# A change to a kernel

A Trainium2 kernel in raw Bass. Each change is traced through the code before it is run; then its result is given, and at the end why.

## The inputs

From the reference program:

~~~python
D_MODEL = 1024
BATCH = 1
SEQ = 1024
DEPTH = 1
DEC_BATCH = 1
DEC_SEQ = 512
PAST_LEN = 128
N_META = 16
GRID_W = 64
HEAD_DIM = 64
NA_HEADS = 8
NA_WIDTH = NA_HEADS * HEAD_DIM
NA_MAX_KH = 8
NA_KW = 16
DIFF_HEADS = 4
DIFF_WIDTH = DIFF_HEADS * 2 * HEAD_DIM
MIX_WIDTH = NA_WIDTH + DIFF_WIDTH
PROJ_WIDTH = 3 * NA_WIDTH + 3 * DIFF_WIDTH
Q_BLOCK = 128
ROPE_THETA = 10000.0
N_EXPERTS = 16
EC_CAPACITY_FACTOR = 2
D_FF_EXPERT = 2048
RMS_EPS = 1e-6
SUBLN_EPS = 1e-5
kernel_name = 'hymba_na_diffattn_ec_encoder'
_drawn_inputs = setup_inputs
def setup_inputs(seed: int = 0) -> dict:
    key = jax.random.key(seed)
    ks = jax.random.split(key, 20)
    f32 = jnp.float32
    nrm = lambda k, shape, s: jax.random.normal(k, shape, f32) * s
    return {
        'x_prompt': nrm(ks[0], (BATCH, SEQ, D_MODEL), 1.0),
        'x_sample': nrm(ks[1], (DEC_BATCH, DEC_SEQ, D_MODEL), 1.0),
        'meta_tokens': nrm(ks[2], (N_META, D_MODEL), 1.0),
        'norm_mix': 1.0 + nrm(ks[3], (DEPTH, D_MODEL), 0.01),
        'w_in': nrm(ks[4], (DEPTH, D_MODEL, PROJ_WIDTH), D_MODEL ** -0.5),
        'na_rpb': nrm(ks[5], (DEPTH, NA_HEADS, 2 * NA_MAX_KH - 1, 2 * NA_KW - 1), 0.02),
        'na_meta_bias': nrm(ks[6], (DEPTH, NA_HEADS, N_META), 0.02),
        'lambda_q1': nrm(ks[7], (DEPTH, HEAD_DIM), 0.1),
        'lambda_k1': nrm(ks[8], (DEPTH, HEAD_DIM), 0.1),
        'lambda_q2': nrm(ks[9], (DEPTH, HEAD_DIM), 0.1),
        'lambda_k2': nrm(ks[10], (DEPTH, HEAD_DIM), 0.1),
        'diff_subln': 1.0 + nrm(ks[11], (DEPTH, 2 * HEAD_DIM), 0.01),
        'w_out': nrm(ks[12], (DEPTH, MIX_WIDTH, D_MODEL), MIX_WIDTH ** -0.5),
        'norm_ffn': 1.0 + nrm(ks[13], (DEPTH, D_MODEL), 0.01),
        'w_router': nrm(ks[14], (DEPTH, D_MODEL, N_EXPERTS), D_MODEL ** -0.5),
        'w_gate': nrm(ks[15], (DEPTH, N_EXPERTS, D_MODEL, D_FF_EXPERT), D_MODEL ** -0.5),
        'w_up': nrm(ks[16], (DEPTH, N_EXPERTS, D_MODEL, D_FF_EXPERT), D_MODEL ** -0.5),
        'w_down': nrm(ks[17], (DEPTH, N_EXPERTS, D_FF_EXPERT, D_MODEL), D_FF_EXPERT ** -0.5),
        'final_norm': 1.0 + nrm(ks[18], (D_MODEL,), 0.01),
    }
def setup_inputs(seed=0):
    import zlib
    import numpy as np
    out = dict(_drawn_inputs(seed))
    spreads = {}
    factors = {'norm_mix': 4.65,
     'na_rpb': 8.0,
     'na_meta_bias': 8.0,
     'lambda_k1': 14.103,
     'lambda_q2': 5.126,
     'lambda_k2': 8.0,
     'diff_subln': 6.807,
     'norm_ffn': 4.663,
     'final_norm': 33.461,
     'lambda_q1': 4.076}
    for name, (base, spread) in spreads.items():
        noise = np.random.default_rng([zlib.crc32(name.encode()), seed]).standard_normal(out[name].shape)
        drawn = base * np.exp(spread * noise) if base else spread * noise
        out[name] = __import__('jax').numpy.asarray(drawn.astype(out[name].dtype))
    for name, factor in factors.items():
        out[name] = (out[name] * factor).astype(out[name].dtype)
    return out
~~~

## The kernel

This version passes the check below. Parts that the changes do not touch are left out, as marked.

~~~python
from contextlib import ExitStack
import numpy as np
import concourse.bass as bass
from concourse import mybir
f32 = mybir.dt.float32
f32r = mybir.dt.float32r
u32 = mybir.dt.uint32
ALU = mybir.AluOpType
ACT = mybir.ActivationFunctionType
AX = mybir.AxisListType
P = 128
D = 1024
KD = D // P
N_META = 16
GRID_W = 64
DH = 64
NA_HEADS = 8
N_PROMPT, N_SAMPLE = 1024, 512
N_REAL = N_PROMPT + N_SAMPLE
FULL = N_REAL // P
TAIL = 2 * N_META
NTOK = N_REAL + TAIL
NT = FULL + 1
PT = N_PROMPT // P
NA_W = 512
PROJ = 3072
UNITS = 4
N_EXP = 16
D_FF = 2048
CAP_P = 2 * (N_PROMPT + N_META) // N_EXP
CAP_S = 2 * (N_SAMPLE + N_META) // N_EXP
SLOTS = CAP_P + CAP_S
HS = SLOTS // 2
KH, KW = 8, 16
# ... lines 35 to 39 left out
FCH = 256
# ... lines 41 to 44 left out
NRAW, NW = 4, 6
MIXR = 4
LEAD = 4
WIN, QW, QR = 32, 16, 8
WSTART = (0, 8, 24, 32)
KROWS = (12, 12, 8)
KCOLS = tuple(n * WIN for n in KROWS)
SLOT = sum(KCOLS) + 3 * N_META
BOFF = (0, KCOLS[0] + N_META, KCOLS[0] + KCOLS[1] + 2 * N_META)
TROWS = 32
# ... lines 55 to 60 stand in the diff
        for block in blocks:
            for kind in range(3):
                out.append((ct, kind, block))
# ... lines 64 to 69 left out
class Chain:
    def __init__(self, sem):
        self.sem, self.base, self.n, self.total = sem, 0, 0, 0
    def enter(self, i, per):
        self.per, self.base, self.n = per, self.total + i * per, 0
    def leave(self, turns):
        assert self.n == self.per, (self.n, self.per)
        self.total += turns * self.per
        self.base, self.n = self.total, 0
    def mark(self, ins):
        ins.then_inc(self.sem, 1)
        self.n += 1
    def settle(self, eng):
        eng.wait_ge(self.sem, self.base + self.n)
    def flat(self):
# ... lines 85 to 91 stand in the diff
    ROFF = 2 * KH - 1
    COFF = 2 * KW - 1
    bias_h = nc.dram_tensor("window_bias", (NA_HEADS, 3, QW, TROWS * WIN), f32, kind="Internal")
    bias_d = bias_h.ap()
    ctx = ExitStack()
    with ctx:
# ... lines 98 to 100 left out
        def at(name, shape, off, dt=f32):
# ... lines 102 to 112 left out
        R = Region(start)
        ident = R("ident", [P, P])
# ... lines 115 to 123 left out
        ms2 = R("ms2", [P, 2, 1])
        rstd = R("rstd", [P, 2, 1])
        nmax = R("nmax", [P, 2, 2])
        mx0 = R("mx0", [P, 2, 1])
# ... lines 128 to 132 left out
        idxT = R("idxT", [HS, 2, N_EXP], u32)
        gateT = R("gateT", [HS, 2, N_EXP])
# ... lines 135 to 137 left out
        rstd_d = R("rstd_d", [P, NT, UNITS])
        const_end = R.off
        R = Region(const_end)
# ... lines 141 to 166 left out
        R = Region(after_v0)
# ... lines 168 to 172 left out
        R = Region(kind_off)
# ... lines 174 to 177 left out
        R = Region(const_end)
# ... lines 179 to 183 left out
        R = Region(after_w)
        mixs = R("mixs", [P, 2, D])
        mixT_hi = R("mixT_hi", [P, 2, KD, P], f32r)
        mixT_lo = R("mixT_lo", [P, 2, KD, P], f32r)
        xr = R("xr", [P, 2, D])
        x2 = R("x2", [P, 2, D])
        xn2 = R("xn2", [P, 2, D])
# ... lines 191 to 206 stand in the diff
        w_hi = R("w_hi", [P, NW, PIECE], f32r)
        w_lo = R("w_lo", [P, NW, PIECE], f32r)
        xg = R("xg", [HS, 2, D])
        xe = R("xe", [P, KD, 2, SLOTS], f32r)
# ... lines 211 to 218 left out
        R = Region(const_end)
# ... lines 220 to 223 left out
        ps = ctx.enter_context(nc.psum_tensor("ps", [P, 8 * 512], f32))
        BANK = 512
        def sem(name):
            return ctx.enter_context(nc.semaphore(name))
# ... lines 228 to 250 left out
        wo_hi_done, wo_lo_done, mixT_hi_done = sem("wo_hi_done"), sem("wo_lo_done"), sem("mixT_hi_done")
        w_out_in, sub_ms, sub_rstd = sem("w_out_in"), sem("sub_ms"), sem("sub_rstd")
        mixs_in = [sem(f"mixs_in{b}") for b in range(2)]
        mixs_d, mT_ready, mT_evac = sem("mixs_d"), sem("mT_ready"), sem("mT_evac")
        xr_in = [sem(f"xr_in{b}") for b in range(2)]
        o_ready, x2_ready = sem("o_ready"), sem("x2_ready")
        x2_out = [sem(f"x2_out{b}") for b in range(2)]
        xn2_out = [sem(f"xn2_out{b}") for b in range(2)]
        ss2_ready, ms2_ready, rstd2_ready = sem("ss2_ready"), sem("ms2_ready"), sem("rstd2_ready")
        xn2_ready, h2_ready, h2_evac = sem("xn2_ready"), sem("h2_ready"), sem("h2_evac")
# ... lines 261 to 266 stand in the diff
        xgT_ready, xe_hi_done, xe_lo_done = sem("xgT_ready"), sem("xe_hi_done"), sem("xe_lo_done")
        gu_ready, part_done, sum_done, silu_done = sem("gu_ready"), sem("part_done"), sem("sum_done"), sem("silu_done")
        hf_done, hid_hi, hid_lo = sem("hf_done"), sem("hid_hi"), sem("hid_lo")
        dn_ready, ypart_done, yT_done, yt_ready = sem("dn_ready"), sem("ypart_done"), sem("yT_done"), sem("yt_ready")
# ... lines 271 to 273 left out
        xf_in = [sem(f"xf_in{n}") for n in range(FULL // 2)]
# ... lines 275 to 318 left out
        def key_chunks(kind, block):
            first = (0, 1, 4)[kind]
            return [4 * (first + j) + block for j in range(KCOLS[kind] // P)]
        first_of = [min(s for s, x in enumerate(NA) if x[0] == ct) for ct in range(3)] + [NS]
        def stores(slot):
# ... lines 324 to 329 stand in the diff
            row = int(np.prod(handle.shape[1:]))
            return bass.AP(tensor=handle, offset=off, ap=[[row, handle.shape[0]]] + dims)
        @block.sync
        def _(sp):
            for b in range(2):
                for done in (xn2_out[b], y_out[b]):
                    sp.sem_inc(done, CREDIT)
            sp.dma_start(ident[:, :], ident_in).then_inc(const_in, 16)
            sp.dma_start(vec[:, :], vecs).then_inc(const_in, 16)
            sp.dma_start(lam4[:, :, :], lambdas.partition_broadcast(P)).then_inc(const_in, 16)
            sp.dma_start(cos[:, :], rope[0]).then_inc(const_in, 16)
            sp.dma_start(sin[:, :], rope[1]).then_inc(const_in, 16)
            sp.dma_start(pmask[:, :], pair_mask).then_inc(const_in, 16)
# ... lines 343 to 362 left out
            CS = TROWS * WIN
            HS_ = 3 * QW * CS
# ... lines 365 to 431 left out
            for u in range(UNITS):
                for s in range(NS + 2):
# ... lines 434 to 444 left out
                    if s >= 2:
# ... lines 446 to 451 left out
                        else:
                            dst = bass.AP(tensor=mix_d.tensor, offset=first_token(kind, block) * D + u * P,
                                          ap=[[GRID_W * D, QR], [D, QW], [1, P]])
                            sp.dma_start(dst, mix[:, g % MIXR, :]).then_inc(mix_out[g % MIXR], 16)
            for u in range(UNITS):
# ... lines 457 to 460 left out
                for s in range(DS + 3):
# ... lines 462 to 465 left out
                    if 0 <= s - 2 < DS and s - 2 != FULL:
                        t, rows = DF[s - 2][:2]
                        g = df_store(u, t)
# ... lines 469 to 500 stand in the diff
                    sp.wait_ge(lo_done, PIECES * e + n + 1)
                    if n < GU:
                        c = n // 2
                        src = (w_gate, w_up)[n % 2][one, :, c * FCH:(c + 1) * FCH].rearrange("o (k p) f -> p (o k) f", p=P)
                        dst = raw[:, n % NRAW, :].rearrange("p (k f) -> p k f", f=FCH)
                    else:
                        c = n - GU
                        src = w_down[one, :, c * P:(c + 1) * P].rearrange("o (m p) n -> p (o m) n", p=P)
                        dst = raw[:, n % NRAW, :].rearrange("p (m n) -> p m n", n=P)
                    sp.dma_start(dst, src).then_inc(raw_in[n % NRAW], 16)
            sp.wait_ge(added, N_EXP + 1)
            sp.dma_start(g_fin[:, :], final_norm.partition_broadcast(P)).then_inc(g_in, 16)
# ... lines 513 to 522 left out
        def _(act):
            own = Chain(act_own)
            def copy(out, in_, scale=1.0):
                return act.activation(out, in_, ACT.Copy, scale=scale)
# ... lines 527 to 620 left out
            for u in range(UNITS):
                last = u == UNITS - 1
                for s in range(DS + 3 + last):
# ... lines 624 to 650 left out
                    if 0 <= n < DS:
                        t, rows, keep, k0, kt = DF[n]
                        act.wait_ge(df_mix, u * DS + n + 1 + CREDIT)
                        act.wait_ge(df_sq, u * DS + max(n - 1, 0) + CREDIT)
                        apart(act)
# ... lines 656 to 708 stand in the diff
                freed(act, e, n)
                copy(w_hi[:, n % NW, :], raw[:, n % NRAW, :]).then_inc(hi_done, 1)
            def hidden_hi(e, m):
                i = NF * e + m
                act.wait_ge(hf_done, i + 1)
                act.wait_ge(dn_ready, KD * e + KD)
                copy(hid[:, m, 0, :], hf[:, m % 2, :]).then_inc(hid_hi, 1)
            def xe_hi_part(turn):
                for k in range(KD):
                    act.wait_ge(xgT_ready, turn * (KD // 2) + k // 2 + 1)
                    off = (k // 2) * BANK + (k % 2) * SLOTS
                    copy(xe[:, k, 0, :], ps[:, off:off + SLOTS], vec[:, KD + k:KD + k + 1]).then_inc(xe_hi_done, 1)
# ... lines 721 to 726 left out
            def expert(e, last):
                for m in range(NF):
# ... lines 729 to 731 left out
                    src = ps[:, 2 * (m % 2) * BANK:2 * (m % 2 + 1) * BANK].rearrange("p (j n) -> p j n", j=2)
# ... lines 733 to 741 left out
                for d in range(KD):
# ... lines 743 to 749 left out
                    act.wait_ge(dn_ready, i + 1 + KD)
                    act.wait_ge(yT_done, i + CREDIT)
                    off = (4 + d % 2) * BANK + SLOTS
                    copy(y_part[:, d % 2, :], ps[:, off:off + SLOTS]).then_inc(ypart_done, 1)
                result_rows(e, 1)
            act.sem_inc(ye_a, 1)
            for n in range(LEAD):
                split_hi(0, n)
            xe_hi_part(0)
            for e in range(N_EXP):
                expert(e, e == N_EXP - 1)
            for n in range(PAIRS):
                act.wait_ge(xf_in[n], 16)
                for b in range(2):
                    act.wait_ge(rstd3, 2 * n + CREDIT)
                    act.activation(junk3[:, b, :], xf[:, 2 * n + b, :], ACT.Square,
                                   scale=D ** -0.5, accum_out=ms2[:, b, :]).then_inc(ss3, 1)
        @block.vector
        def _(dve):
            own = Chain(dve_own)
            for started in (xn_ready, h_scaled, wq_lo_done, v_evac, na_sb, na_mix, df_et_d, df_mix, y3, sum_done,
                            yT_done):
                dve.sem_inc(started, CREDIT)
            dve.memset(half_neg[:, :], -0.5).then_inc(consts_dve, 1)
            dve.memset(mask_fill[:, :], MASKED).then_inc(fill_ready, 1)
            dve.wait_ge(const_in, 16 * 6)
            for n in range(2):
                dve.tensor_tensor_reduce(out=lam4[:, 2 * n, :], in0=lam4[:, 2 * n, :], in1=lam4[:, 2 * n + 1, :],
                                         scale=1.0, scalar=0.0, op0=ALU.mult, op1=ALU.add,
# ... lines 779 to 790 left out
            def a_scale(i, bs, rows):
                for b in bs:
                    dve.wait_ge(xT_ready, 2 * i + b + 1 + CREDIT)
                    src = ps[:, 2 * b * BANK:(2 * b + 2) * BANK].rearrange("p (k r) -> p k r", r=P)
# ... lines 795 to 1001 left out
            dve.tensor_scalar(ms_d[:, :, :], ms_d[:, :, :], 1.0 / (P * keep2), SUB_EPS / keep2, ALU.mult, ALU.add).then_inc(sub_ms, 1)
            own.mark(dve.memset(aff[:, :], -1.0))
# ... lines 1004 to 1016 stand in the diff
                    src = ps[:, h * BANK:(h + 1) * BANK].rearrange("p (k r) -> p k r", r=P)
                    ks = slice(k0, k0 + KD // 2)
                    dve.scalar_tensor_tensor(out=mixT_lo[:, b, ks, 0:rows], in0=src[:, :, 0:rows],
# ... lines 1020 to 1104 stand in the diff
            def split_lo(e, n):
                e, n = (e + 1, n - PIECES) if n >= PIECES else (e, n)
                dve.wait_ge(hi_done, PIECES * e + n + 1)
                dve.tensor_tensor(w_lo[:, n % NW, :], raw[:, n % NRAW, :], w_hi[:, n % NW, :].bitcast(f32),
                                  ALU.subtract).then_inc(lo_done, 1)
            def hidden_lo(e, m):
                dve.wait_ge(hid_hi, NF * e + m + 1)
                dve.tensor_tensor(hid[:, m, 1, :], hf[:, m % 2, :], hid[:, m, 0, :].bitcast(f32),
                                  ALU.subtract).then_inc(hid_lo, 1)
# ... lines 1114 to 1126 left out
            def expert(e, last):
# ... lines 1128 to 1131 left out
                for m in range(NF):
# ... lines 1133 to 1142 left out
                    dve.tensor_tensor(hf[:, m % 2, :], sil[:, m % 2, :], gusum[:, m % 2, 1, :],
                                      ALU.mult).then_inc(hf_done, 1)
                hidden_lo(e, NF - 1)
                split_lo(e, NF - 1 + LEAD - 1)
                for d in range(KD):
# ... lines 1148 to 1153 left out
                        result_rows(e, 0)
                    dve.wait_ge(ypart_done, i + 1)
                    off = (4 + d % 2) * BANK
                    dve.tensor_tensor(yT[:, d, :], ps[:, off:off + SLOTS], y_part[:, d % 2, :],
                                      ALU.add).then_inc(yT_done, 1)
                result_rows(e, 1)
            dve.sem_inc(lo_done, NRAW)
            dve.sem_inc(sum_done, 1)
            dve.sem_inc(yT_done, 1)
            dve.sem_inc(ye_d, 1)
            for n in range(LEAD - 1):
                split_lo(0, n)
# ... lines 1166 to 1177 left out
        def _(pe):
# ... lines 1179 to 1303 left out
            for u in range(UNITS):
# ... lines 1305 to 1341 left out
                for s in range(1, DS + 1 + last):
# ... lines 1343 to 1381 left out
                        ins.then_inc(df_o, 1)
                    if not last and 0 <= s - 9 < 4:
# ... lines 1384 to 1402 stand in the diff
                    for j, (x, w) in enumerate(((mixT_hi, wo_hi), (mixT_hi, wo_lo), (mixT_lo, wo_hi))):
                        ins = pe.matmul(ps[0:rows, off:off + 512], x[:, b, k, 0:rows], w[:, k, n * 512:(n + 1) * 512],
# ... lines 1405 to 1458 stand in the diff
                    for hh in range(2):
                        off = (k // 2) * BANK + (k % 2) * SLOTS + hh * HS
                        ins = pe.transpose(ps[:, off:off + HS], xg[:, hh, k * P:(k + 1) * P], ident[0:HS, 0:HS])
# ... lines 1462 to 1499 left out
            def result_columns(e, d):
# ... lines 1501 to 1503 left out
                    pe.wait_ge(ye_d, 2 * e + d // 4 + 1)
                for hh in range(2):
                    off = (6 + hh) * BANK + (d % 4) * P
                    ins = pe.transpose(ps[0:HS, off:off + P], yT[:, d, hh * HS:(hh + 1) * HS], ident[:, :])
                if d % 4 == 3:
                    ins.then_inc(yt_ready, 1)
            pe.sem_inc(dn_ready, KD)
            gathered_to_columns(0)
            for e in range(N_EXP):
                expert(e, e == N_EXP - 1)
        @block.gpsimd
        def _(pool):
            def rsqrt(out, in_, expo):
                return pool.tensor_tensor(out, in_, expo, ALU.pow)
            for started in (rstd_ready, rstd3):
                pool.sem_inc(started, CREDIT)
            pool.wait_ge(consts_dve, 1)
            def stats(i, bs, rows, ready, src, eps_in, done):
                for b in bs:
                    pool.wait_ge(ready, 2 * i + b + 1)
                    apart(pool)
                    pool.tensor_scalar(src[0:rows, b, :], src[0:rows, b, :], RMS_EPS, None, ALU.add).then_inc(eps_in, 1)
                    pool.wait_ge(eps_in, 2 * i + b + 1)
                    rsqrt(rstd[0:rows, b, :], src[0:rows, b, :], half_neg[0:rows, 0:1]).then_inc(done, 1)
            with pool.Fori(0, PAIRS) as i:
                stats(i, (0, 1), P, ss_ready, ms, ms_ready, rstd_ready)
            stats(PAIRS, (0,), TAIL, ss_ready, ms, ms_ready, rstd_ready)
# ... lines 1531 to 1539 stand in the diff
                pool.wait_ge(xn2_out[b], full + CREDIT)
                pool.wait_ge(x2_out[b], full)
            def gather(turn):
                pool.tensor_copy(idx_gather[:, :].rearrange("p (h o) -> p h o", o=1),
                                 idxT[:, :, bass.ds(turn, 1)]).then_inc(idx_cp, 1)
                pool.wait_ge(idx_cp, turn + 1)
                apart(pool)
                for hh in range(2):
                    pool.indirect_dma_start(
                        out=xg[:, hh, :], out_offset=None, in_=h_d,
                        in_offset=bass.IndirectOffsetOnAxis(ap=idx_gather[:, hh:hh + 1], axis=0)).then_inc(gather_in, 16)
# ... lines 1551 to 1573 left out
def kernel(**inputs):
# ... lines 1575 to 1583 left out
    rope = np.stack([np.concatenate([c, c, c, c]), np.concatenate([-s, s, -s, s])]).astype(np.float32)
    ones = np.ones((P, KD // 2), np.float32)
    arrays = {
# ... lines 1587 to 1595 left out
        "lambdas": np.stack([a[f"lambda_{n}"][0] for n in ("q1", "k1", "q2", "k2")]),
        "vecs": np.concatenate([a["norm_mix"][0].reshape(KD, P).T, a["norm_ffn"][0].reshape(KD, P).T, ones,
                                np.repeat(a["diff_subln"][0][:, None], KD // 2, axis=1)], axis=1),
# ... lines 1599 to 1604 stand in the diff
    aps = [nc.dram_tensor(n, x.shape, mybir.dt.from_np(x.dtype), kind="ExternalInput").ap() for n, x in arrays.items()]
    out = nc.dram_tensor(_OUT, (N_REAL, D), f32, kind="ExternalOutput").ap()
# ... lines 1607 to 1610 left out
~~~

## The check

Each version is built for the chip and then run in the instruction-level simulator with its race detector on. The run must end, and the outputs must be finite and agree with the reference within bounds. A version can fail by a data race, a semaphore race, a deadlock, NaN or inf, wrong values, a read of memory that it has not written, or a refusal by the build. The simulator fills memory that was never written with NaN and refuses most reads of bytes that still belong to an earlier tile.

## Change 1, to the kernel above

~~~diff
--- before.py
+++ after.py
@@ -55,6 +55,11 @@
 VCH = 24
 SLOT_DMAS = 31 + 3
 CREDIT = 1
+PART = (N_PROMPT + N_META) // 2
+LANES = 80
+ROUNDS_P = -(-CAP_P // 8)
+ROUNDS_S = -(-CAP_S // 8)
+EARLY = ROUNDS_P - ROUNDS_S
 def na_steps():
     out = []
     for ct, blocks in enumerate(((0,), (1, 2), (3,))):
@@ -85,7 +90,7 @@
         self.total = self.base + self.n
         self.base, self.n = self.total, 0
 def build(nc, x_all, w_in, w_out, w_router, w_gate, w_up, w_down, rpb, meta_bias, lambdas, vecs,
-          final_norm, rope, ident_in, pair_mask, y):
+          final_norm, rope, ident_in, flip_in, pair_mask, y):
     acc_d = nc.dram_tensor("residual_rows", (NTOK, D), f32, kind="Internal").ap()
     mix_d = nc.dram_tensor("mixed_heads", (NTOK, D), f32, kind="Internal").ap()
     h_d = nc.dram_tensor("normed_rows", (NTOK, D), f32, kind="Internal").ap()
@@ -191,16 +196,20 @@
         h2T = R("h2T", [P, 2, KD, P])
         R = Region(after_h)
         aff_all = R("aff_all", [N_EXP, NTOK])
-        aff = R("aff", [48, N_PROMPT + N_META])
+        aff = R("aff", [LANES, N_SAMPLE + N_META])
         junk2 = R("junk2", [P, 2, D])
         lg_e = R("lg_e", [P, 2, N_EXP])
         lg_a = R("lg_a", [P, 2, N_EXP])
-        top_v = R("top_v", [48, 136])
-        top_i = R("top_i", [48, 136], u32)
-        top_f = R("top_f", [48, 136])
-        top_m = R("top_m", [48, 136])
-        slot_r = R("slot_r", [N_EXP, SLOTS])
-        slot_g = R("slot_g", [N_EXP, SLOTS])
+        top_v = R("top_v", [LANES, 8 * ROUNDS_P])
+        top_i = R("top_i", [LANES, 8 * ROUNDS_P], u32)
+        top_f = R("top_f", [LANES, 8 * ROUNDS_P])
+        top_m = R("top_m", [LANES, 8 * ROUNDS_P])
+        slots = R("slots", [N_EXP, 2, SLOTS])
+        rivals = R("rivals", [N_EXP, 2, CAP_P])
+        flip = R("flip", [HS, 2 * HS])
+        rivalsT = R("rivalsT", [HS, 2, 2, N_EXP])
+        wins = R("wins", [HS, 2, N_EXP])
+        rowT = R("rowT", [HS, 2, N_EXP])
         assert R.off <= after_w
         R = Region(const_end)
         raw = R("raw", [P, NRAW, PIECE])
@@ -261,6 +270,7 @@
         lg_ready, lg_max, lg_exp, lg_aff = sem("lg_ready"), sem("lg_max"), sem("lg_exp"), sem("lg_aff")
         affT_ready, affT_evac = sem("affT_ready"), sem("affT_evac")
         slots_ready, slotT_ready, idx_ready = sem("slots_ready"), sem("slotT_ready"), sem("idx_ready")
+        flip_rows, rivals_done, rivals_ready = sem("flip_rows"), sem("rivals_done"), sem("rivals_ready")
         raw_in = [sem(f"raw_in{b}") for b in range(NRAW)]
         hi_done, lo_done = sem("hi_done"), sem("lo_done")
         idx_cp, gather_in = sem("idx_cp"), sem("gather_in")
@@ -324,6 +334,10 @@
             total = df_store(UNITS - 1, NT - 1) + 1
             return (total - slot + MIXR - 1) // MIXR
         PAIRS = FULL // 2
+        def c_tile(T):
+            return FULL if T == 0 else T - 1
+        def c_rows(T):
+            return TAIL if T == 0 else P
         w_in_v = w_in.rearrange("(k p) n -> p k n", p=P)
         w_out_v = w_out.rearrange("(k p) n -> p k n", p=P)
         def bcast(handle, off, dims):
@@ -469,32 +483,31 @@
                         sp.wait_ge(df_mix, DS * u + s - 1 + CREDIT)
                         col = u * P + NA_W
                         sp.dma_start(mix_d[t * P:t * P + rows, col:col + P], mix[0:rows, g % MIXR, :]).then_inc(mix_out[g % MIXR], 16)
-            def c_loads(T, b, rows):
-                if not isinstance(T, int) or T >= 2:
+            def c_loads(T):
+                b, rows, row = T % 2, c_rows(T), c_tile(T) * P
+                if T >= 2:
                     sp.wait_ge(mT_ready, T - 1)
-                sp.dma_start(mixs[0:rows, b, :], mix_d[bass.ds(T * P, rows), :]).then_inc(mixs_in[b], 16)
-                if not isinstance(T, int) or T >= 2:
+                sp.dma_start(mixs[0:rows, b, :], mix_d[row:row + rows, :]).then_inc(mixs_in[b], 16)
+                if T >= 2:
                     sp.wait_ge(x2_ready, T - 1)
-                sp.dma_start(xr[0:rows, b, :], x_all[bass.ds(T * P, rows), :]).then_inc(xr_in[b], 16)
-            def c_stores(t, b, rows):
-                sp.wait_ge(x2_ready, t + 1)
-                sp.dma_start(acc_d[bass.ds(t * P, rows), :], x2[0:rows, b, :]).then_inc(x2_out[b], 16)
-                sp.wait_ge(xn2_ready, t + 1)
-                sp.dma_start(h_d[bass.ds(t * P, rows), :], xn2[0:rows, b, :]).then_inc(xn2_out[b], 16)
+                sp.dma_start(xr[0:rows, b, :], x_all[row:row + rows, :]).then_inc(xr_in[b], 16)
+            def c_stores(T):
+                b, rows, row = T % 2, c_rows(T), c_tile(T) * P
+                sp.wait_ge(x2_ready, T + 1)
+                sp.dma_start(acc_d[row:row + rows, :], x2[0:rows, b, :]).then_inc(x2_out[b], 16)
+                sp.wait_ge(xn2_ready, T + 1)
+                sp.dma_start(h_d[row:row + rows, :], xn2[0:rows, b, :]).then_inc(xn2_out[b], 16)
             for b in range(MIXR):
                 sp.wait_ge(mix_out[b], 16 * stores(b))
             sp.wait_ge(df_sq, DS * UNITS + CREDIT)
-            for b in range(2):
-                c_loads(b, b, P)
-            with sp.Fori(0, PAIRS - 1) as i:
-                for b in range(2):
-                    c_loads(2 * i + b + 2, b, P)
-                    c_stores(2 * i + b, b, P)
-            c_loads(FULL, 0, TAIL)
-            c_stores(FULL - 2, 0, P)
-            c_stores(FULL - 1, 1, P)
-            c_stores(FULL, 0, TAIL)
-            sp.wait_ge(lg_ready, NT)
+            for T in range(2):
+                c_loads(T)
+            sp.dma_start(flip[:, :], flip_in).then_inc(flip_rows, 16)
+            for T in range(NT):
+                if T + 2 < NT:
+                    c_loads(T + 2)
+                c_stores(T)
+            sp.wait_ge(wo_lo_done, KD)
             with sp.Fori(0, N_EXP) as e:
                 one = bass.ds(e, 1)
                 for n in range(PIECES):
@@ -656,53 +669,51 @@
                         act.activation(e_sq[0:keep, n % 2, :], mix[0:keep, df_store(u, t) % MIXR, :], ACT.Square,
                                        accum_out=ms_d[0:keep, t, u:u + 1]).then_inc(df_sq, 1)
             act.wait_ge(df_sq, DS * UNITS + CREDIT)
-            def mix_hi(T, b, rows):
+            def mix_hi(T):
+                b, rows = T % 2, c_rows(T)
                 act.wait_ge(mT_ready, T + 1)
-                if not isinstance(T, int) or T >= 2:
+                if T >= 2:
                     act.wait_ge(o_ready, T - 1)
                 for h in range(2):
                     k0 = h * KD // 2
                     src = ps[:, h * BANK:(h + 1) * BANK].rearrange("p (k r) -> p k r", r=P)
                     copy(mixT_hi[:, b, k0:k0 + KD // 2, 0:rows], src[:, :, 0:rows],
                          vec[:, 2 * KD + k0:2 * KD + k0 + 1]).then_inc(mixT_hi_done, 1)
-            def softmax_rows(t, b, rows):
-                act.wait_ge(lg_max, t + 1)
+            def softmax_rows(T):
+                b, rows, row = T % 2, c_rows(T), c_tile(T) * P
+                act.wait_ge(lg_max, T + 1)
                 act.activation(lg_e[0:rows, b, :], ps[0:rows, 6 * BANK:6 * BANK + N_EXP], ACT.Exp,
                                bias=nmax[0:rows, b, 0:1], accum_out=ssum[0:rows, b, 0:1]).then_inc(lg_exp, 1)
-                act.wait_ge(affT_ready, t + 1)
-                copy(aff_all[:, bass.ds(t * P, rows)],
+                act.wait_ge(affT_ready, T + 1)
+                copy(aff_all[:, row:row + rows],
                      ps[0:N_EXP, 6 * BANK + 128:6 * BANK + 128 + rows]).then_inc(affT_evac, 1)
-            def squares2(T, b, rows):
+            def squares2(T):
+                b, rows = T % 2, c_rows(T)
                 act.wait_ge(x2_ready, T + 1)
-                if not isinstance(T, int) or T >= 2:
+                if T >= 2:
                     act.wait_ge(rstd2_ready, T - 1)
                 act.activation(junk2[0:rows, b, :], x2[0:rows, b, :], ACT.Square,
                                scale=D ** -0.5, accum_out=ms2[0:rows, b, :]).then_inc(ss2_ready, 1)
-            def normed(T, b, rows):
+            def normed(T):
+                b, rows = T % 2, c_rows(T)
                 act.wait_ge(rstd2_ready, T + 1)
                 act.wait_ge(xn2_out[b], 8 * (T - b) + CREDIT)
-                if not isinstance(T, int) or T >= 1:
+                if T >= 1:
                     act.wait_ge(h2_ready, T - 1 + CREDIT)
                 copy(xn2[0:rows, b, :], x2[0:rows, b, :], rstd[0:rows, b, :]).then_inc(xn2_ready, 1)
-            mix_hi(0, 0, P)
-            squares2(0, 0, P)
-            mix_hi(1, 1, P)
-            normed(0, 0, P)
-            squares2(1, 1, P)
-            def c_slot(t, b, ahead):
-                if ahead:
-                    mix_hi(t + 2, b, ahead)
-                if ahead or b:
-                    normed(t + 1, 1 - b, P if ahead else TAIL)
-                softmax_rows(t, b, P if ahead or b else TAIL)
-                if ahead:
-                    squares2(t + 2, b, ahead)
-            with act.Fori(0, PAIRS - 1) as i:
-                for b in range(2):
-                    c_slot(2 * i + b, b, P)
-            c_slot(FULL - 2, 0, TAIL)
-            c_slot(FULL - 1, 1, 0)
-            c_slot(FULL, 0, 0)
+            mix_hi(0)
+            squares2(0)
+            mix_hi(1)
+            normed(0)
+            squares2(1)
+            for T in range(NT):
+                if T + 2 < NT:
+                    mix_hi(T + 2)
+                if T + 1 < NT:
+                    normed(T + 1)
+                softmax_rows(T)
+                if T + 2 < NT:
+                    squares2(T + 2)
             def split_hi(e, n):
                 e, n = (e + 1, n - PIECES) if n >= PIECES else (e, n)
                 act.wait_ge(raw_in[n % NRAW], 16 * (e * (PIECES // NRAW) + n // NRAW) + 16)
@@ -1004,13 +1015,15 @@
             own.settle(dve)
             dve.wait_ge(sub_rstd, 1)
             own.flat()
-            def heads_scaled(T, b, rows):
+            def heads_scaled(T):
+                b, rows, t = T % 2, c_rows(T), c_tile(T)
                 dve.wait_ge(mixs_in[b], 8 * (T - b) + 16)
                 heads = mixs[0:rows, b, NA_W:D].rearrange("p (h f) -> p h f", f=P)
-                dve.tensor_tensor(heads, heads, rstd_d[0:rows, bass.ds(T, 1), :]
+                dve.tensor_tensor(heads, heads, rstd_d[0:rows, t:t + 1, :]
                                   .rearrange("p o (h f) -> p (o h) f", f=1).to_broadcast([rows, UNITS, P]),
                                   ALU.mult).then_inc(mixs_d, 1)
-            def mix_lo(T, b, rows):
+            def mix_lo(T):
+                b, rows = T % 2, c_rows(T)
                 for h in range(2):
                     dve.wait_ge(mixT_hi_done, 2 * T + h + 1)
                     k0 = h * KD // 2
@@ -1020,85 +1033,115 @@
                                              scalar=vec[:, 2 * KD + k0:2 * KD + k0 + 1],
                                              in1=mixT_hi[:, b, ks, 0:rows].bitcast(f32),
                                              op0=ALU.mult, op1=ALU.subtract).then_inc(mT_evac, 1)
-            def residual(T, b, rows):
+            def residual(T):
+                b, rows = T % 2, c_rows(T)
                 dve.wait_ge(o_ready, T + 1)
                 dve.wait_ge(xr_in[b], 8 * (T - b) + 16)
-                if not isinstance(T, int) or T >= 2:
+                if T >= 2:
                     dve.wait_ge(x2_out[b], 8 * (T - b))
                     dve.wait_ge(xn2_ready, T - 1)
                 off = (2 + 2 * b) * BANK
                 dve.tensor_tensor(x2[0:rows, b, :], ps[0:rows, off:off + D], xr[0:rows, b, :],
                                   ALU.add).then_inc(x2_ready, 1)
-            def h2_columns(t, b, rows):
-                dve.wait_ge(h2_ready, t + 1 + CREDIT)
+            def h2_columns(T):
+                b, rows = T % 2, c_rows(T)
+                dve.wait_ge(h2_ready, T + 1 + CREDIT)
                 src = ps[:, 6 * BANK:8 * BANK].rearrange("p (k r) -> p k r", r=P)
                 dve.tensor_tensor(h2T[:, b, :, 0:rows], src[:, :, 0:rows],
                                   bcast(vec, KD, [[1, KD], [0, rows]]), ALU.mult).then_inc(h2_evac, 1)
-            def softmax_rows(t, b, rows):
-                dve.wait_ge(lg_ready, t + 1)
+            def softmax_rows(T):
+                b, rows = T % 2, c_rows(T)
+                dve.wait_ge(lg_ready, T + 1)
                 dve.tensor_reduce(nmax[0:rows, b, 0:1], ps[0:rows, 6 * BANK:6 * BANK + N_EXP], AX.X, ALU.max,
                                   negate=True).then_inc(lg_max, 1)
-                dve.wait_ge(lg_exp, t + 1)
+                dve.wait_ge(lg_exp, T + 1)
                 own.mark(dve.reciprocal(rec[0:rows, b, 0:1], ssum[0:rows, b, 0:1]))
                 own.settle(dve)
                 dve.tensor_scalar(lg_a[0:rows, b, :], lg_e[0:rows, b, :], rec[0:rows, b, 0:1], None,
                                   ALU.mult).then_inc(lg_aff, 1)
-            for b in range(2):
-                heads_scaled(b, b, P)
-            for b in range(2):
-                mix_lo(b, b, P)
-                residual(b, b, P)
-            heads_scaled(2, 0, P)
-            def c_slot(t, b, ahead):
-                rows = P if ahead or b else TAIL
-                h2_columns(t, b, rows)
-                if ahead:
-                    mix_lo(t + 2, b, ahead)
-                softmax_rows(t, b, rows)
-                if ahead == P:
-                    heads_scaled(t + 3, 1 - b, P)
-                if ahead:
-                    residual(t + 2, b, ahead)
-            with dve.Fori(0, PAIRS - 1) as i:
-                own.enter(i, 2)
-                for b in range(2):
-                    c_slot(2 * i + b, b, P)
-                own.leave(PAIRS - 1)
-            c_slot(FULL - 2, 0, TAIL)
-            c_slot(FULL - 1, 1, 0)
-            c_slot(FULL, 0, 0)
-            own.flat()
+            def best_eight(r, lanes):
+                own.settle(dve)
+                top = top_v[0:lanes, 8 * r:8 * r + 8]
+                own.mark(dve.max(top, aff[0:lanes, :]))
+                own.settle(dve)
+                own.mark(dve.max_index(top_i[0:lanes, 8 * r:8 * r + 8], top, aff[0:lanes, :]))
+                own.mark(dve.match_replace(aff[0:lanes, :], top, aff[0:lanes, :], -1.0))
+            def prompt_rows():
+                dve.wait_ge(affT_evac, 1 + PT + CREDIT)
+                own.mark(dve.tensor_copy(aff[0:N_EXP, 0:N_META], aff_all[:, N_REAL:N_REAL + N_META]))
+                own.mark(dve.tensor_copy(aff[0:N_EXP, N_META:PART], aff_all[:, 0:PART - N_META]))
+                own.mark(dve.tensor_copy(aff[32:32 + N_EXP, 0:PART], aff_all[:, PART - N_META:N_PROMPT]))
+            for T in range(2):
+                heads_scaled(T)
+            for T in range(2):
+                mix_lo(T)
+                residual(T)
+            heads_scaled(2)
+            for T in range(NT):
+                h2_columns(T)
+                if T + 2 < NT:
+                    mix_lo(T + 2)
+                softmax_rows(T)
+                if T + 3 < NT:
+                    heads_scaled(T + 3)
+                if T == PT + 1:
+                    prompt_rows()
+                if PT + 1 <= T < NT - 2:
+                    first = (T - PT - 1) * EARLY // 2
+                    for r in range(first, first + EARLY // 2):
+                        best_eight(r, 48)
+                if T + 2 < NT:
+                    residual(T + 2)
             dve.wait_ge(affT_evac, NT + CREDIT)
-            own.mark(dve.tensor_copy(aff[0:N_EXP, N_META:N_META + N_PROMPT], aff_all[:, 0:N_PROMPT]))
-            own.mark(dve.tensor_copy(aff[32:48, N_META:N_META + N_SAMPLE], aff_all[:, N_PROMPT:N_REAL]))
-            own.mark(dve.tensor_copy(aff[0:N_EXP, 0:N_META], aff_all[:, N_REAL:N_REAL + N_META]))
-            own.mark(dve.tensor_copy(aff[32:48, 0:N_META], aff_all[:, N_REAL + N_META:NTOK]))
+            own.mark(dve.tensor_copy(aff[64:64 + N_EXP, 0:N_META], aff_all[:, N_REAL + N_META:NTOK]))
+            own.mark(dve.tensor_copy(aff[64:64 + N_EXP, N_META:N_META + N_SAMPLE], aff_all[:, N_PROMPT:N_REAL]))
+            for r in range(EARLY, ROUNDS_P):
+                best_eight(r, LANES)
             own.settle(dve)
-            for r in range(-(-CAP_P // 8)):
-                top = top_v[:, 8 * r:8 * r + 8]
-                own.mark(dve.max(top, aff[:, :]))
-                own.settle(dve)
-                own.mark(dve.max_index(top_i[:, 8 * r:8 * r + 8], top, aff[:, :]))
-                own.mark(dve.match_replace(aff[:, :], top, aff[:, :], -1.0))
-                own.settle(dve)
             own.mark(dve.tensor_copy(top_f[:, :], top_i[:, :]))
             own.settle(dve)
-            for p0, first, meta0, cap, s0 in ((0, 0, N_REAL, CAP_P, 0), (32, N_PROMPT, N_REAL + N_META, CAP_S, CAP_P)):
+            S0 = 8 * EARLY
+            parts = ((0, 0, CAP_P, -N_META, N_REAL, slots, 0), (32, 0, CAP_P, PART - N_META, None, rivals, 0),
+                     (64, S0, CAP_S, N_PROMPT - N_META, N_REAL + N_META, slots, CAP_P))
+            for p0, t0, cap, shift, meta0, dst, s0 in parts:
                 lanes = slice(p0, p0 + N_EXP)
-                shift = first - N_META
-                own.mark(dve.tensor_scalar(top_m[lanes, 0:cap], top_f[lanes, 0:cap], float(N_META),
-                                           float(meta0 - shift), ALU.is_lt, ALU.mult))
-                own.settle(dve)
-                own.mark(dve.scalar_tensor_tensor(out=slot_r[:, s0:s0 + cap], in0=top_f[lanes, 0:cap],
-                                                  scalar=float(shift), in1=top_m[lanes, 0:cap],
-                                                  op0=ALU.add, op1=ALU.add))
-                own.mark(dve.tensor_copy(slot_g[:, s0:s0 + cap], top_v[lanes, 0:cap]))
+                if meta0 is not None:
+                    own.mark(dve.tensor_scalar(top_m[lanes, 0:cap], top_f[lanes, t0:t0 + cap], float(N_META),
+                                               float(meta0 - shift), ALU.is_lt, ALU.mult))
+            own.settle(dve)
+            for p0, t0, cap, shift, meta0, dst, s0 in parts:
+                lanes = slice(p0, p0 + N_EXP)
+                if meta0 is not None:
+                    own.mark(dve.scalar_tensor_tensor(out=dst[:, 0, s0:s0 + cap], in0=top_f[lanes, t0:t0 + cap],
+                                                      scalar=float(shift), in1=top_m[lanes, 0:cap],
+                                                      op0=ALU.add, op1=ALU.add))
+                else:
+                    own.mark(dve.tensor_scalar(dst[:, 0, s0:s0 + cap], top_f[lanes, t0:t0 + cap], float(shift), None, ALU.add))
+                own.mark(dve.tensor_copy(dst[:, 1, s0:s0 + cap], top_v[lanes, t0:t0 + cap]))
             own.settle(dve)
             dve.memset(mx0[:, 0, :], 0.0).then_inc(slots_ready, 1)
             dve.wait_ge(slotT_ready, 1)
-            for hh in range(2):
-                own.mark(dve.tensor_copy(idxT[:, hh, 0:N_EXP], ps[0:HS, hh * P:hh * P + N_EXP]))
-                own.mark(dve.tensor_copy(gateT[:, hh, 0:N_EXP], ps[0:HS, (2 + hh) * P:(2 + hh) * P + N_EXP]))
+            rest = CAP_P - HS
+            own.mark(dve.tensor_copy(rivalsT[:, 0, :, :], ps[0:HS, BANK:BANK + 2 * N_EXP].rearrange("p (n o) -> p n o", n=2)))
+            own.mark(dve.tensor_copy(rivalsT[0:rest, 1, :, :],
+                                     ps[0:rest, BANK + 2 * N_EXP:BANK + 4 * N_EXP].rearrange("p (n o) -> p n o", n=2)))
+            own.settle(dve)
+            dve.memset(mx0[:, 0, :], 0.0).then_inc(rivals_done, 1)
+            ours = ps[0:HS, 0:4 * N_EXP].rearrange("p (h n o) -> p h n o", h=2, n=2)
+            own.mark(dve.tensor_copy(gateT[:, :, :], ours[:, :, 1, :]))
+            own.mark(dve.tensor_copy(rowT[:, :, :], ours[:, :, 0, :]))
+            dve.wait_ge(rivals_ready, 1)
+            own.settle(dve)
+            theirs = ps[0:HS, 2 * BANK:2 * BANK + 4 * N_EXP].rearrange("p (h n o) -> p h n o", h=2, n=2)
+            own.mark(dve.tensor_tensor(wins[:, :, :], gateT[:, :, :], theirs[:, :, 1, :], ALU.is_ge))
+            own.mark(dve.tensor_tensor(rowT[:, :, :], rowT[:, :, :], theirs[:, :, 0, :], ALU.subtract))
+            own.settle(dve)
+            own.mark(dve.tensor_tensor(rowT[:, :, :], rowT[:, :, :], wins[:, :, :], ALU.mult))
+            own.mark(dve.tensor_tensor(gateT[:, :, :], gateT[:, :, :], theirs[:, :, 1, :], ALU.max))
+            own.settle(dve)
+            own.mark(dve.tensor_tensor(rowT[:, :, :], rowT[:, :, :], theirs[:, :, 0, :], ALU.add))
+            own.settle(dve)
+            own.mark(dve.tensor_copy(idxT[:, :, :], rowT[:, :, :]))
             own.settle(dve)
             dve.memset(mx0[:, 0, :], 0.0).then_inc(idx_ready, 1)
             own.flat()
@@ -1384,19 +1427,21 @@
                         v_rows(UNITS + u + 1, s - 9)
             pe.wait_ge(wo_lo_done, KD)
             pe.wait_ge(df_mix, DS * UNITS + CREDIT)
-            def heads_to_columns(T, b, rows):
+            def heads_to_columns(T):
+                b, rows = T % 2, c_rows(T)
                 pe.wait_ge(mixs_d, T + 1)
-                if not isinstance(T, int) or T >= 1:
+                if T >= 1:
                     pe.wait_ge(mT_evac, 2 * T)
                 if rows < P:
                     apart(pe)
                 for k in range(KD):
                     ins = pe.transpose(ps[:, k * P:k * P + rows], mixs[0:rows, b, k * P:(k + 1) * P], ident[0:rows, 0:rows])
                 ins.then_inc(mT_ready, 1)
-            def project_out(T, b, n, rows):
+            def project_out(T, n):
+                b, rows = T % 2, c_rows(T)
                 if n == 0:
                     pe.wait_ge(mT_evac, 2 * T + 2)
-                    if not isinstance(T, int) or T >= 2:
+                    if T >= 2:
                         pe.wait_ge(x2_ready, T - 1)
                 off = (2 + 2 * b + n) * BANK
                 for k in range(KD):
@@ -1405,54 +1450,62 @@
                                         start=(k == 0 and j == 0), stop=(k == KD - 1 and j == 2))
                 if n == 1:
                     ins.then_inc(o_ready, 1)
-            def h2_to_columns(t, b, rows):
-                pe.wait_ge(xn2_ready, t + 1)
-                pe.wait_ge(affT_evac, t + CREDIT)
+            def h2_to_columns(T):
+                b, rows = T % 2, c_rows(T)
+                pe.wait_ge(xn2_ready, T + 1)
+                pe.wait_ge(affT_evac, T + CREDIT)
                 if rows < P:
                     apart(pe)
                 for k in range(KD):
                     off = 6 * BANK + k * P
                     ins = pe.transpose(ps[:, off:off + rows], xn2[0:rows, b, k * P:(k + 1) * P], ident[0:rows, 0:rows])
                 ins.then_inc(h2_ready, 1)
-            def logits(t, b, rows):
-                pe.wait_ge(h2_evac, t + 1)
+            def logits(T):
+                b, rows = T % 2, c_rows(T)
+                pe.wait_ge(h2_evac, T + 1)
                 for k in range(KD):
                     ins = pe.matmul(ps[0:rows, 6 * BANK:6 * BANK + N_EXP], h2T[:, b, k, 0:rows], w_rt[:, k, :],
                                     start=(k == 0), stop=(k == KD - 1))
                 ins.then_inc(lg_ready, 1)
-            def affinities_to_columns(t, b, rows):
-                pe.wait_ge(lg_aff, t + 1)
+            def affinities_to_columns(T):
+                b, rows = T % 2, c_rows(T)
+                pe.wait_ge(lg_aff, T + 1)
                 if rows < P:
                     apart(pe)
                 pe.transpose(ps[0:N_EXP, 6 * BANK + 128:6 * BANK + 128 + rows], lg_a[0:rows, b, :],
                              ident[0:rows, 0:rows]).then_inc(affT_ready, 1)
-            for b in range(2):
-                heads_to_columns(b, b, P)
+            for T in range(2):
+                heads_to_columns(T)
                 for n in range(2):
-                    project_out(b, b, n, P)
-            def c_slot(t, b, ahead):
-                rows = P if ahead or b else TAIL
-                h2_to_columns(t, b, rows)
-                if ahead:
-                    heads_to_columns(t + 2, b, ahead)
-                logits(t, b, rows)
-                if ahead:
-                    project_out(t + 2, b, 0, ahead)
-                affinities_to_columns(t, b, rows)
-                if ahead:
-                    project_out(t + 2, b, 1, ahead)
-            with pe.Fori(0, PAIRS - 1) as i:
-                for b in range(2):
-                    c_slot(2 * i + b, b, P)
-            c_slot(FULL - 2, 0, TAIL)
-            c_slot(FULL - 1, 1, 0)
-            c_slot(FULL, 0, 0)
+                    project_out(T, n)
+            for T in range(NT):
+                h2_to_columns(T)
+                if T + 2 < NT:
+                    heads_to_columns(T + 2)
+                logits(T)
+                if T + 2 < NT:
+                    project_out(T + 2, 0)
+                affinities_to_columns(T)
+                if T + 2 < NT:
+                    project_out(T + 2, 1)
             pe.wait_ge(slots_ready, 1)
-            for n, src in enumerate((slot_r, slot_g)):
-                for hh in range(2):
-                    off = (2 * n + hh) * P
-                    ins = pe.transpose(ps[0:HS, off:off + N_EXP], src[:, hh * HS:(hh + 1) * HS], ident[0:N_EXP, 0:N_EXP])
+            pe.wait_ge(flip_rows, 16)
+            rest = CAP_P - HS
+            for hh, r0, m in ((0, rest, HS), (1, 0, rest)):
+                for n in range(2):
+                    off = BANK + (2 * hh + n) * N_EXP
+                    pe.transpose(ps[0:m, off:off + N_EXP], rivals[:, n, r0:r0 + m], ident[0:N_EXP, 0:N_EXP])
+            for hh in range(2):
+                for n in range(2):
+                    off = (2 * hh + n) * N_EXP
+                    ins = pe.transpose(ps[0:HS, off:off + N_EXP], slots[:, n, hh * HS:(hh + 1) * HS], ident[0:N_EXP, 0:N_EXP])
             ins.then_inc(slotT_ready, 1)
+            pe.wait_ge(rivals_done, 1)
+            for hh, rows in ((0, HS), (1, rest)):
+                off = 2 * BANK + 2 * hh * N_EXP
+                ins = pe.matmul(ps[0:HS, off:off + 2 * N_EXP], flip[0:rows, hh * HS:(hh + 1) * HS],
+                                rivalsT[0:rows, hh, :, :], start=True, stop=True)
+            ins.then_inc(rivals_ready, 1)
             def gathered_to_columns(turn):
                 pe.wait_ge(gather_in, 32 * (turn + 1))
                 for k in range(KD):
@@ -1531,9 +1584,8 @@
             pool.wait_ge(sub_ms, 1)
             rsqrt(rstd_d[:, :, :].rearrange("p t u -> p (t u)"), ms_d[:, :, :].rearrange("p t u -> p (t u)"),
                   bcast(half_neg, 0, [[0, NT * UNITS]])).then_inc(sub_rstd, 1)
-            with pool.Fori(0, PAIRS) as i:
-                stats(i, (0, 1), P, ss2_ready, ms2, ms2_ready, rstd2_ready)
-            stats(PAIRS, (0,), TAIL, ss2_ready, ms2, ms2_ready, rstd2_ready)
+            for T in range(NT):
+                stats(T // 2, (T % 2,), c_rows(T), ss2_ready, ms2, ms2_ready, rstd2_ready)
             pool.wait_ge(idx_ready, 1)
             for b in range(2):
                 full = 16 * (PAIRS + (1 - b))
@@ -1599,6 +1651,8 @@
         "final_norm": a["final_norm"],
         "rope": rope,
         "ident": np.eye(P, dtype=np.float32),
+        "flip": np.concatenate([np.eye(HS, dtype=np.float32)[::-1],
+                                np.eye(HS, HS, HS - (CAP_P - HS), dtype=np.float32)[::-1]], axis=1),
         "pair_mask": np.kron(np.eye(2, dtype=np.float32), np.ones((N_META, DH), np.float32)),
     }
     arrays = {f"{n}_dram": np.ascontiguousarray(x) for n, x in arrays.items()}
~~~

### Trace

1. The hunks in diff order:
- Constants: `PART`, `LANES`, `ROUNDS_P`, `ROUNDS_S`, `EARLY`. `build` gains `flip_in`.
- Buffers: `aff`, `top_*` reshaped. `slots`, `rivals`, `flip`, `rivalsT`, `wins`, `rowT` added. `slot_r`, `slot_g` removed.
- Semaphores: `flip_rows`, `rivals_done`, `rivals_ready`.
- Tile order: `c_tile`, `c_rows` put the tail at T=0.
- sync: unrolled loads and stores, a flip load, and the gate before the expert weights moves from `lg_ready` to `wo_lo_done`.
- scalar: the C stage is unrolled (banks 0, 1, 6).
- vector: unrolled C stage, early top-k rounds, three lane groups, a merge of two lists.
- tensor: unrolled C stage, new transposes into banks 0 and 1, matmuls into bank 2.
- gpsimd: unrolled `stats`.
- host: the array `flip`.

2. Constants. CAP_P = 2*1040//16 = 130 and CAP_S = 2*528//16 = 66. SLOTS = 196, HS = 98, ROUNDS_P = 17, ROUNDS_S = 9, EARLY = 8, PART = 520, NT = 13, PT = 8. `top_v` has 136 columns. The sample list starts at S0 = 64 and ends at 130, inside 136. `aff` has 528 columns, so 520 and 528 both fit.

3. Tile order. T=0 gives tile 12 with 32 rows, T=1 gives tile 0, T=12 gives tile 11. `c_loads` reads rows 1536:1568 for T=0 and 0:128 for T=1. `heads_scaled` takes `rstd_d[0:rows, t:t + 1, :]` with t = 12 at T=0, matching `ms_d[0:keep, t, ...]`. `aff_all[:, row:row + rows]` also goes by tile number. Mapping closes.

4. Loop semaphores. `stats(T // 2, (T % 2,), ...)` waits for 2*(T//2)+T%2+1 = T+1, which is 1, 7 and 13 for T = 0, 6, 12. `mixs_in[b]` is awaited at 8*(T-b)+16: 16 at T=0, 32 at T=3, 112 at T=12. Seven even loads give 112. The pool's final `xn2_out[b]` waits use 16*7+1 and 16*6+1, met by seven and six stores plus the credit. Counts close.

5. Does the new order deadlock? At slot T=0 the vector engine needs load 3, issued after `c_stores(0)`. That store needs `xn2_ready` 1, from `normed(0)`, which stands ahead of the scalar loop and needs `rstd2_ready` 1. Slot 9's `prompt_rows` waits `affT_evac` >= 1+8+1 = 10, which is nine evacuations, T=0..8. None needs vector work later than slot 8's `softmax_rows`. No cycle.

6. Weight gate. With `lg_ready` NT gone, may `raw` land under live operands? By sync's program order, `c_stores(12)` has waited for `xn2_ready` 13, hence `x2_ready` 13 and `o_ready` 13, so every projection has read `wo_hi` and `wo_lo`. Only the last logits can remain, reading `h2T` and `w_rt`. The layout from `const_end` is left out, so an overlap with `w_rt` cannot be settled here.

7. Early rounds. T=9 gives first = 0 and rounds 0..3; T=10 gives rounds 4..7. The rest are 8..16 on 80 lanes. Each round settles before `max` and again before `max_index`, and the next round settles after `match_replace`. The copies into lanes 0..15 and 32..47 follow the settle on the memset; lanes 64..79 are filled later and settled before round 8. The sample gets exactly nine rounds. The ordering closes.

8. Is anything read unwritten? `dve.tensor_copy(top_f[:, :], top_i[:, :])` reads all 80 lanes and 136 columns, yet lanes 48..79 of columns 0..63 are not written by rounds 0..7. The bytes lie in a region reused from earlier stages, whose layout is left out. If never written, they hold the NaN fill read as u32, which converts to a finite number. The results in lanes 64..79 of columns 0..63 are not used, since that part starts at t0 = 64. This is a possible fault, not a certain one.

9. Index arithmetic. Lane 0, index 3: 3-16+1552 = 1539, meta row 3. Index 20 gives 4. Lane 32, index 0 gives 504, matching `aff_all[:, PART - N_META:N_PROMPT]`. Lane 64, index 0: 1008+544 = 1552; index 16 gives 1024. All match.

10. Merge rule. With A and B both descending, slot i must take the larger of A[i] and B[129-i], i = 0..129; that yields the top 130 of the union. `wins`, `rowT` and `gateT` implement it if `theirs` holds B[129-i] for prompt slots and zero for sample slots. Row = (ours-theirs)*wins+theirs is exact in fp32. Each `tensor_tensor` has at most one PSUM input, as the Trainium skill's PSUM page asks.

11. Banks. Rival transposes go to bank 1, ours to bank 0. `slots_ready` follows all residuals and `mix_lo` calls, so old readers are finished. The matmuls enter bank 2 after `rivals_done`, while the vector engine reads bank 0: different banks. The vector engine reads bank 2 after `rivals_ready`. `rivalsT[0:32, 1]` is written before its read. No race.

12. Does the first half of `flip` reverse correctly? rest = 32. `rivalsT[q, 0]` is B[32+q]. Slot p needs B[129-p], so q = 97-p. `np.eye(98)[::-1]` has its one at (q, 97-q). Correct for slots 0..97.

13. Second half: slot 98+p, p = 0..31, needs B[31-p]; `rivalsT[q, 1]` is B[q], so ones are needed at (q, 31-q) for q = 0..31. The host builds `np.eye(HS, HS, HS - (CAP_P - HS), ...)[::-1]`, with k = +66. A positive k is above the diagonal: ones at (i, i+66) for i = 0..31. Reversing the rows moves row i to 97-i, so ones lie at rows 66..97, column 163-row. Row 97 has column 66; row 66 has column 97.

14. The matmul takes `flip[0:rows, hh * HS:(hh + 1) * HS]` with rows = 32, that is rows 0..31. Those are all zero. Could the concatenation shift them? It is on axis 1, so rows stay. The product for hh=1 is therefore zero in all 98 output partitions.

15. Consequence: for slots 98..129 `theirs` is row 0 and gate 0. Affinities are softmax outputs, non-negative, so `is_ge` gives 1 and A[98..129] stays. B[0..31], the 32 best prompt tokens of rows 504..1023 for each expert, are compared with nothing and dropped; weak tokens of the first half take their place. Indices remain in bounds and numbers finite. Dropped tokens have the largest gates, so their expert outputs vanish from the residual before the final norm. All 16 experts are affected.

16. Weighing: the zero block in `flip` is certain on every schedule and changes routing for 32 of 130 prompt slots per expert. Behind it come the unwritten `top_i` block and the unseen overlap under `raw`, both only possible. The forecast is a run that ends, with finite outputs that disagree with the reference.

Verdict before the run: it gives wrong values (chance of passing: 4 in 100).

### Result

The version read memory that it had not written, or went out of bounds.

~~~text
RuntimeError: Attempt to read data for sbuf tensor top_i_121 (id: 78) accessed memory that's potentially conflicting with
  - wq_lo_76 (line 110, 
~~~

## Trying a fix

Step 8 names the read: `top_i_121` is the source of the `top_f` copy, and its unwritten block holds bytes conflicting with `wq_lo_76` from line 110; the message is cut there. Only written blocks may be copied. Steps 13 and 14 found the zero half of `flip`, mended too.

~~~diff
--- before.py
+++ after.py
@@ -1099,5 +1099,6 @@
                 best_eight(r, LANES)
             own.settle(dve)
-            own.mark(dve.tensor_copy(top_f[:, :], top_i[:, :]))
+            own.mark(dve.tensor_copy(top_f[0:48, :], top_i[0:48, :]))
+            own.mark(dve.tensor_copy(top_f[64:LANES, 8 * EARLY:], top_i[64:LANES, 8 * EARLY:]))
             own.settle(dve)
             S0 = 8 * EARLY
@@ -1653,5 +1654,5 @@
         "ident": np.eye(P, dtype=np.float32),
         "flip": np.concatenate([np.eye(HS, dtype=np.float32)[::-1],
-                                np.eye(HS, HS, HS - (CAP_P - HS), dtype=np.float32)[::-1]], axis=1),
+                                np.eye(HS, HS, CAP_P - 2 * HS, dtype=np.float32)[::-1]], axis=1),
         "pair_mask": np.kron(np.eye(2, dtype=np.float32), np.ones((N_META, DH), np.float32)),
     }
~~~

Lanes 0..47 have all 136 columns written, and lanes 64..79 have columns 64..135, so both copies read only written bytes and cover every later use. With k = -66 the reversed ones lie at (q, 31-q), giving slots 98..129 their rivals and sample slots zero. Both new marks are settled together. The left-out layout under `raw` and `flip` may still hide a race. Chance of passing: 77 in 100.

The patched version passed the check.

The run confirms the patched version, which was not run on a chip. The patch cures the refused read: the unwritten corner of `top_i` is no longer copied, and nothing used later is lost. The early rounds, the tile order and the merge all stay, with no wait added. The `flip` hunk was not run alone, so the pass does not prove that the old block alone would have failed. The code shows no further place to mend.

## Why change 1 failed

The deciding rule is the check's own: most reads of bytes that still belong to an earlier tensor are refused, whether or not the result is used, and this `tensor_copy` is one of them. Before the change every round covered all 48 lanes, and 17 rounds filled all 136 columns.

By the code, a chip would not be harmed by this read. Stale u32 bits would become numbers in parts of `top_f` that `parts` never selects.

The trace in hindsight. Step 8 found the very read, then filed it as "a possible fault, not a certain one". It assumed that the left-out layout decided the matter and that unused finite results were harmless. Neither excuses the read: no earlier line writes that block of `top_i`, and the check lists a read of memory that the version has not written as a failure. The layout decides only whether such a read meets the NaN fill or an older tensor's bytes; here the message names `wq_lo_76`. Step 16 should therefore have ranked it first, because the copy runs before the `flip` matmul.

Steps 13 to 15 stand on recount. The patched version builds that block from `CAP_P - 2 * HS`, and it passed. What the old block does to the values was not run.

Step 6 left an overlap with `w_rt` open, but printed lines close it. Expert loads wait for `lo_done` >= 1, and in the failing version `dve.sem_inc(lo_done, NRAW)` follows the vector engine's wait on `affT_evac` for all 13 tiles, hence all logits. Step 6 was also wrong that only the last logits can remain after `xn2_ready` 13: the last `h2_to_columns`, the softmax and the top-k rounds can remain too. The same increment follows those.

To carry over. When some rounds of a loop are narrowed to fewer lanes, recount the written rectangle of each output against every later whole-tensor read. In a reused SBUF region this checker refuses most reads of an unwritten corner, even if the result is never used.
